# A change to a kernel

A Trainium2 kernel in Tile for eight cores. Each change is traced through the code before it is run; then its result is given, and at the end why.

## The inputs

From the reference program:

~~~python
D_MODEL = 1024
BATCH = 1
SEQ = 256
DEPTH = 1
POOL_WIDTH = D_MODEL // 2
POOL_WINDOWS = (2, 4, 8, 16)
POOL_GROUPS = len(POOL_WINDOWS)
POOL_GROUP_DIM = POOL_WIDTH // POOL_GROUPS
HEAD_DIM = 64
ATTN_WIDTH = D_MODEL - POOL_WIDTH
ATTN_HEADS = ATTN_WIDTH // HEAD_DIM
MIX_WIDTH = POOL_WIDTH + ATTN_WIDTH
MOBA_BLOCK = 256
MOBA_TOPK = 3
Q_CHUNK = 128
ROPE_THETA = 10000.0
MEM_LEN = 256
XATTN_HEADS = 4
XATTN_HEAD_DIM = D_MODEL // XATTN_HEADS
D_FF = 2816
CONV_WIDTH = 3
EPS = 1e-6
kernel_name = 'hybrid_pool_moba_xattn_convffn'
_drawn_inputs = setup_float32
def setup_float32(seed: int = 0) -> dict:
    key = jax.random.key(0)
    ks = jax.random.split(key, 24)
    f32 = jnp.float32
    def nrm(k, shape, scale):
        return jax.random.normal(k, shape, f32) * scale
    def gain(k, shape):
        return 1.0 + 0.1 * jax.random.normal(k, shape, f32)
    L = DEPTH
    return {
        'x': jax.random.normal(ks[0], (BATCH, SEQ, D_MODEL), f32),
        'mem': jax.random.normal(ks[1], (BATCH, MEM_LEN, D_MODEL), f32),
        'norm_mix_g': gain(ks[2], (L, D_MODEL)),
        'w_in': nrm(ks[3], (L, D_MODEL, POOL_WIDTH + 3 * ATTN_WIDTH), D_MODEL ** -0.5),
        'pool_w': nrm(ks[4], (L, POOL_GROUPS, POOL_GROUP_DIM, POOL_GROUP_DIM), POOL_GROUP_DIM ** -0.5),
        'pool_scale': gain(ks[5], (L, POOL_WIDTH)),
        'q_norm_g': gain(ks[6], (L, HEAD_DIM)),
        'k_norm_g': gain(ks[7], (L, HEAD_DIM)),
        'w_out': nrm(ks[8], (L, MIX_WIDTH, D_MODEL), MIX_WIDTH ** -0.5),
        'norm_xattn_g': gain(ks[9], (L, D_MODEL)),
        'norm_mem_g': gain(ks[10], (L, D_MODEL)),
        'w_xq': nrm(ks[11], (L, D_MODEL, D_MODEL), D_MODEL ** -0.5),
        'w_xkv': nrm(ks[12], (L, D_MODEL, 2 * D_MODEL), D_MODEL ** -0.5),
        'xq_norm_g': gain(ks[13], (L, XATTN_HEAD_DIM)),
        'xk_norm_g': gain(ks[14], (L, XATTN_HEAD_DIM)),
        'w_xo': nrm(ks[15], (L, D_MODEL, D_MODEL), D_MODEL ** -0.5),
        'norm_ffn_g': gain(ks[16], (L, D_MODEL)),
        'w_up': nrm(ks[17], (L, D_MODEL, 2 * D_FF), D_MODEL ** -0.5),
        'conv_w': nrm(ks[18], (L, CONV_WIDTH, 2 * D_FF), CONV_WIDTH ** -0.5),
        'conv_b': nrm(ks[19], (L, 2 * D_FF), 0.01),
        'w_down': nrm(ks[20], (L, D_FF, D_MODEL), D_FF ** -0.5),
    }
def setup_float32(seed=0):
    import zlib
    import numpy as np
    out = dict(_drawn_inputs(seed))
    spreads = {}
    factors = {'q_norm_g': 4.457,
     'k_norm_g': 4.672,
     'norm_xattn_g': 5.819,
     'norm_mem_g': 4.079,
     'xq_norm_g': 5.522,
     'xk_norm_g': 5.912,
     'conv_b': 28.457,
     'norm_ffn_g': 2.77}
    for name, (base, spread) in spreads.items():
        noise = np.random.default_rng([zlib.crc32(name.encode()), seed]).standard_normal(out[name].shape)
        drawn = base * np.exp(spread * noise) if base else spread * noise
        out[name] = __import__('jax').numpy.asarray(drawn.astype(out[name].dtype))
    for name, factor in factors.items():
        out[name] = (out[name] * factor).astype(out[name].dtype)
    return out
def setup_inputs():
    return {k: jnp.asarray(v).astype(jnp.bfloat16) for k, v in setup_float32(0).items()}
~~~

## The kernel

This version passes the check below. Parts that the changes do not touch are left out, as marked.

~~~python
import ml_dtypes
import numpy as np
import concourse.bass as bass
from concourse import mybir
BF = mybir.dt.bfloat16
HF = mybir.dt.float16
F32 = mybir.dt.float32
AF = mybir.ActivationFunctionType
OP = mybir.AluOpType
AX = mybir.AxisListType
EPS = 1e-6
ALL = ("core_a", "core_b", "hbm")
QUAD = ("core_a", "core_b")
def input_shard_spec():
    return {
        "w_out": (None, None, ALL),
        "w_xo": (None, None, ALL),
        "w_down": (None, None, ALL),
        "w_xq": (None, None, QUAD),
        "norm_xattn_g": (None, ALL),
        "norm_ffn_g": (None, ALL),
    }
def _constants():
    ident = np.eye(128, dtype=np.float32)
    q, k = np.arange(128)[:, None], np.arange(128)[None, :]
    causal = np.where(k <= q, 0.0, -1e30).astype(np.float32)
    swap = np.zeros((128, 128), np.float32)
    sums = np.zeros((128, 128), np.float32)
# ... lines 29 to 36 left out
    inv = (np.float32(10000.0) ** (-np.arange(32, dtype=np.float32) / np.float32(32))).astype(np.float32)
    ang = (pos[None, :] * inv[np.arange(128) % 32][:, None]).astype(np.float32)
    cs = np.concatenate([np.cos(ang), np.sin(ang)], axis=1)
# ... lines 40 to 52 left out
def kernel(tc, ins, outs):
# ... lines 54 to 62 left out
    def gate(dma, inst):
        tc.add_manual_dep(
            dma.ins,
            inst.ins.name,
            mybir.DependencyInfo(mybir.DependencyClass.Sync, mybir.DependencyReason.DATA),
            reason="load order",
        )
# ... lines 70 to 73 left out
    ):
        T = lambda name, shape, dt=BF: sb.tile(shape, dt, name=name)
        W = lambda name, shape, dt=F32: pw.tile(shape, dt, name=name, tag="w")
        pool_own, pool_g = T("pool_own", [64, 256], HF), T("pool_g", [64, 8, 256], HF)
        att_own, att_g = T("att_own", [64, 256], HF), T("att_g", [64, 8, 256], HF)
# ... lines 79 to 88 left out
        x_sb = [T(f"x_sb{t}", [128, 1024]) for t in range(2)]
        m_sb = [T(f"m_sb{t}", [128, 1024]) for t in range(2)]
        ca, cb, cs = T("ca", [128, 256]), T("cb", [128, 384]), T("cs", [128, 512], HF)
        ident, causal = ca[:, 0:128], ca[:, 128:256]
        swap, sums, causal_t = cb[:, 0:128], cb[:, 128:256], cb[:, 256:384]
# ... lines 94 to 101 left out
        own = nc.tensor.snap(ppe * 128)
        wqk, wvu = T("wqk", [128, 8, 128]), T("wvu", [128, 8, 128])
        w_in = ins["w_in"][0].rearrange("(p k) n -> p k n", k=8)
        def load_in(dst, c0):
            nc.sync.dma_start(out=dst, in_=w_in[:, :, bass.ds(c0, dst.shape[2])])
        load_in(wqk[:, :, 0:64], pid * 64 + 512)
# ... lines 108 to 114 left out
        band = T("band", [128, 2, 256])
# ... lines 116 to 125 left out
        wkv = T("wkv", [128, 2, 8, 256])
        w_xkv = ins["w_xkv"][0].rearrange("(p k) n -> p k n", k=8)
        wq = T("wq", [128, 8, 256])
        sel = T("sel", [128, 2], F32)
        crow = T("crow", [8, 352])
        def load_kv(j):
            return [nc.sync.dma_start(out=wkv[:, j], in_=w_xkv[:, :, bass.ds(grp * 256 + 1024 * j, 256)])]
        def load_q():
            return [nc.sync.dma_start(out=wq[:], in_=ins["w_xq"][0].rearrange("(k p) n -> p k n", k=8))]
        def load_small():
            res = [nc.sync.dma_start(out=sel[:], in_=sel_d[bass.ds(pid % 2, 1), :].to_broadcast([128, 2]))]
            for v in range(2):
                cols = bass.ds(pid * 352 + 2816 * v, 352)
                res.append(nc.sync.dma_start(out=crow[3 * v : 3 * v + 3], in_=ins["conv_w"][0][:, cols]))
                res.append(nc.sync.dma_start(out=crow[6 + v : 7 + v], in_=ins["conv_b"][:, cols]))
            return res
        load_kv(0)
        load_small()
        gm, gmem = T("gm", [128, 8]), T("gmem", [128, 8])
# ... lines 145 to 147 left out
        gxq, gxk = T("gxq", [128, 2]), T("gxk", [128, 2])
        gp = nc.gpsimd
        gp.dma_start(out=gm[:], in_=ins["norm_mix_g"][0].rearrange("(p k) -> p k", k=8))
        gp.dma_start(out=gqk[0:64], in_=ins["q_norm_g"][0].unsqueeze(1))
        gp.dma_start(out=gqk[64:128], in_=ins["k_norm_g"][0].unsqueeze(1))
        gp.dma_start(out=gmem[:], in_=ins["norm_mem_g"][0].rearrange("(p k) -> p k", k=8))
        gp.dma_start(out=pscale[:], in_=ins["pool_scale"][0].rearrange("(g p) -> p g", g=4))
        gp.dma_start(out=g_x[:], in_=ins["norm_xattn_g"][0].unsqueeze(1))
        gp.dma_start(out=gxq[:], in_=ins["xq_norm_g"][0].rearrange("(p k) -> p k", k=2))
        gp.dma_start(out=gxk[:], in_=ins["xk_norm_g"][0].rearrange("(p k) -> p k", k=2))
        gp.dma_start(out=g_f[:], in_=ins["norm_ffn_g"][0].unsqueeze(1))
        wxo = T("wxo", [128, 4, 2, 128])
        wu = T("wu", [128, 8, 704])
        wd = T("wd", [118, 8, 3, 128])
        def load_xo():
            return [
                nc.sync.dma_start(
                    out=wxo[:].rearrange("p h a n -> p h (a n)"),
                    in_=ins["w_xo"][0].rearrange("(h p a) n -> p h (a n)", h=4, a=2),
                )
            ]
        def load_up(k0, k1, vs=(0, 1)):
            w_up = ins["w_up"][0].rearrange("(k p) n -> p k n", k=8)
            return [
                nc.sync.dma_start(
                    out=wu[:, k0:k1, v * 352 : v * 352 + 352],
                    in_=w_up[:, k0:k1, bass.ds(pid * 352 + 2816 * v, 352)],
                )
                for v in vs
            ]
        def load_down():
            w_dn = ins["w_down"][0].rearrange("(R q) n -> q R n", R=8)
            rows = ins["w_down"][0].rearrange("(R q) n -> R (q n)", R=8)
# ... lines 181 to 190 left out
        V, A, PE = nc.vector, nc.scalar, nc.tensor
# ... lines 192 to 194 left out
        ones_c, ones_q = T("ones_c", [128, 1]), T("ones_q", [128, 1])
        ones_b, ones_k = T("ones_b", [128, 64]), T("ones_k", [128, 128])
# ... lines 197 to 199 left out
        eps_c = T("eps_c", [128, 1], F32)
# ... lines 201 to 211 left out
        ):
            sems = list(cc.sems)
            def send(dst, src, pattern="R p f -> S p R f"):
                s = sems.pop(0)
                n = cc.remote_dma_broadcast_einops(dst[:], src[:], remote_sem=s, repeat=pattern)
                cc.wait_inc(s, n, acquire=[dst[:]])
            heat = pb.tile([128, 512], F32, name="heat")
            def keep_warm(n):
                for _ in range(n):
                    PE.matmul(heat[:], lhsT=warm[:, 0:128], rhs=warm[:], start=True, stop=True)
            junk, junk_v = T("junk", [128, 1024]), T("junk_v", [128, 1024])
            F = lambda name, shape: T(name, shape, F32)
            def rms_scale(name, pa, pv, ms, rr, c):
                V.scalar_tensor_tensor(
                    out=ms[:, c], in0=pa[:, c], scalar=1.0 / 1024, in1=pv[:, c], op0=OP.mult, op1=OP.add
                )
                A.activation(rr[:, c], ms[:, c], AF.Ln, bias=eps_c[:])
                A.activation(rr[:, c], rr[:, c], AF.Exp, scale=-0.5)
            def row_fix(name, rr, ex):
                rb, fix, inv = T(name + "b", [128, 2]), F(name + "c", [128, 2]), F(name + "i", [128, 2])
                V.tensor_copy(rb[:], rr[:])
                V.reciprocal(inv[:], rr[:])
                V.tensor_tensor(out=inv[:], in0=inv[:], in1=rb[:], op=OP.mult)
                V.reciprocal(fix[:], inv[:])
                for dst, n in ex:
                    V.scalar_tensor_tensor(out=dst, in0=inv[:], scalar=n * EPS, in1=inv[:], op0=OP.mult, op1=OP.mult)
                return fix
            def scaled_transposes(src, dg, t):
                tps = [W("tp", [128, 4, 128]) for _ in range(2)]
                for h, i, k in ((0, 0, 5), (0, 1, 6), (0, 2, 7), (1, 0, 0), (1, 1, 1), (1, 2, 2), (1, 3, 3), (0, 3, 4)):
                    PE.matmul(
                        tps[h][:, i],
                        lhsT=src[t][:].rearrange("q (p k) -> q k p", k=8)[:, k, :],
                        rhs=dg[:, t],
                        start=i == 0,
                        stop=True,
                        skip_group_check=True,
                    )
                return tps
            def evac(dst, tps, g, gf, t):
                c = slice(t * 128, t * 128 + 128)
                V.tensor_tensor(
                    out=dst[:, 0:4, c], in0=tps[1][:], in1=g[:, 0:4].unsqueeze(2).to_broadcast([128, 4, 128]), op=OP.mult
                )
                for k in range(5, 8):
                    A.activation(dst[:, k, c], tps[0][:, k - 5], AF.Copy, scale=gf[:, k : k + 1])
                V.tensor_scalar(dst[:, 4, c], tps[0][:, 3], gf[:, 4:5], None, op0=OP.mult)
            ma, mv, msm, rm = F("ma", [128, 2]), F("mv", [128, 2]), F("msm", [128, 2]), F("rm", [128, 2])
            def mem_squares(t):
                c = slice(t, t + 1)
                A.activation(junk[:, 0:512], m_sb[t][:, 0:512], AF.Square, accum_out=ma[:, c])
                V.scalar_tensor_tensor(
                    out=junk_v[:, 0:512],
                    in0=m_sb[t][:, 512:1024],
                    scalar=1.0 / 1024,
                    in1=m_sb[t][:, 512:1024],
                    op0=OP.mult,
                    op1=OP.mult,
                    accum_out=mv[:, c],
                )
            keep_warm(10)
            xT, mT = T("xT", [128, 8, 256], HF), T("mT", [128, 8, 256], HF)
            pa, pv, msx, rx = F("pa", [128, 2]), F("pv", [128, 2]), F("msx", [128, 2]), F("rx", [128, 2])
            dx, dm = T("dx", [128, 2, 128]), T("dm", [128, 2, 128])
            gmf, gmemf, gqkf = F("gmf", [128, 8]), F("gmemf", [128, 8]), F("gqkf", [128, 1])
            for t in range(2):
                c = slice(t, t + 1)
                A.activation(junk[:, 0:512], x_sb[t][:, 0:512], AF.Square, accum_out=pa[:, c])
                V.scalar_tensor_tensor(
                    out=junk_v[:, 0:512],
                    in0=x_sb[t][:, 512:1024],
                    scalar=1.0 / 1024,
                    in1=x_sb[t][:, 512:1024],
# ... lines 285 to 288 left out
            for t in range(2):
                rms_scale("x", pa, pv, msx, rx, slice(t, t + 1))
            V.tensor_copy(gmf[:], gm[:])
            gp.tensor_copy(gqkf[:], gqk[:])
            gp.tensor_copy(gmemf[:], gmem[:])
            gp.tensor_copy(ident_h[:], ident)
            gp.tensor_copy(ident_f[:], ident)
            tps = {}
            for t in range(2):
                V.tensor_scalar(dx[:, t], ident, rx[:, t : t + 1], None, op0=OP.mult)
                tps[t] = scaled_transposes(x_sb, dx, t)
            pr = W("pr", [128, 256])
            for t in range(2):
                c = slice(t * 128, t * 128 + 128)
                evac(xT, tps[t], gm, gmf, t)
                for k in range(8):
                    PE.matmul(
                        pr[:, c],
                        lhsT=wqk[:, k],
                        rhs=xT[:, k, c],
                        start=k == 0 and t == 0,
                        stop=k == 7,
                        skip_group_check=True,
                    )
            ex2 = T("ex2", [128, 2, 2])
            st, ro = W("st", [64, 2, 256]), W("ro", [64, 2, 256])
            sq, fq = T("sq", [128, 256]), F("fq", [64, 2, 256])
            t1, t2 = T("t1", [128, 256], HF), T("t2", [128, 256], HF)
            qkT = T("qkT", [64, 2, 256], HF)
            vu = W("vu", [128, 2, 128])
            def vu_matmuls(t):
                for k in range(8):
                    PE.matmul(
                        vu[:, t],
                        lhsT=xT[:, k, t * 128 : t * 128 + 128],
                        rhs=wvu[:, k],
                        start=k == 0,
                        stop=k == 7,
                    )
            for t in range(2):
                c = slice(t * 128, t * 128 + 128)
                A.activation(sq[:, c], pr[:, c], AF.Square)
                if t == 1:
                    vu_matmuls(0)
                V.scalar_tensor_tensor(
                    out=t1[:, c], in0=pr[:, c], scalar=gqkf[:], in1=cs[:, c], op0=OP.mult, op1=OP.mult
                )
                V.scalar_tensor_tensor(
                    out=t2[:, c],
                    in0=pr[:, c],
                    scalar=gqkf[:],
                    in1=cs[:, 256 + t * 128 : 384 + t * 128],
                    op0=OP.mult,
                    op1=OP.mult,
                )
                if t == 0:
                    fixx = row_fix("rx", rx, ((ex2[:, :, 0], 64.0), (ex2[:, :, 1], 1.0)))
                for a in range(2):
                    PE.matmul(
                        st[:, a, c],
                        lhsT=sums[:, a * 64 : a * 64 + 64],
                        rhs=sq[:, c],
                        start=t == 0 and a == 0,
                        stop=False,
                        skip_group_check=True,
                    )
                for a in range(2):
                    PE.matmul(
                        st[:, a, c],
                        lhsT=ex2[:, t, a : a + 1].to_broadcast([128, 64]),
                        rhs=ident,
                        start=False,
                        stop=True,
                        skip_group_check=True,
                    )
                for a in range(2):
                    for i, (mat, src) in enumerate(((ident, t1), (swap, t2))):
                        PE.matmul(
                            ro[:, a, c],
                            lhsT=mat[:, a * 64 : a * 64 + 64],
                            rhs=src[:, c],
                            start=t == 0 and a == 0 and i == 0,
                            stop=i == 1,
                            skip_group_check=True,
                        )
                A.activation(fq[:, :, c], st[:, :, c], AF.Ln)
                A.activation(fq[:, :, c], fq[:, :, c], AF.Exp, scale=-0.5)
                V.tensor_tensor(out=qkT[:, :, c], in0=ro[:, :, c], in1=fq[:, :, c], op=OP.mult)
            sq_, sk_ = W("s_q", [128, 384]), W("s_k", [128, 384])
            for dst, m in ((sq_, causal), (sk_, causal_t)):
                for i in (0, 256):
                    PE.matmul(
                        dst[:, i : i + 128], lhsT=ident, rhs=m, start=i == 0, stop=False, skip_group_check=True
                    )
            vu_matmuls(1)
            kw = dict(start=False, skip_group_check=True)
            PE.matmul(sq_[:, 0:128], lhsT=qkT[:, 0, 0:128], rhs=qkT[:, 1, 0:128], stop=True, **kw)
            PE.matmul(sq_[:, 128:384], lhsT=qkT[:, 0, 128:256], rhs=qkT[:, 1], stop=True, **kw)
            PE.matmul(sk_[:, 0:256], lhsT=qkT[:, 1, 0:128], rhs=qkT[:, 0], stop=False, **kw)
            PE.matmul(sk_[:, 256:384], lhsT=qkT[:, 1, 128:256], rhs=qkT[:, 0, 128:256], stop=False, **kw)
            vs, ub = T("vs", [128, 2, 64], HF), T("ub", [128, 2, 64], HF)
            for t in range(2):
                A.activation(ub[:, t], vu[:, t, 64:128], AF.Copy, scale=fixx[:, t : t + 1])
            for t in range(2):
                A.activation(vs[:, t], vu[:, t, 0:64], AF.Copy, scale=fixx[:, t : t + 1])
            nb = T("nb", [128, 2])
            V.reduce_max(nb[:, 0:1], sq_[:, 0:128], axis=AX.X, negate=True)
            V.reduce_max(nb[:, 1:2], sq_[:, 128:384], axis=AX.X, negate=True)
            pd = W("pd", [64, 256])
            PE.matmul(pd[:], lhsT=ub[:, 0], rhs=band[:, 0], start=True, stop=False, skip_group_check=True)
            PE.matmul(pd[:, 128:256], lhsT=ub[:, 1], rhs=band[:, 1, 128:256], stop=True, **kw)
            for i, t in enumerate((0, 1, 1)):
                PE.matmul(
                    sk_[:, i * 128 : i * 128 + 128],
                    lhsT=nb[:, t : t + 1].to_broadcast([128, 128]),
                    rhs=ident,
                    stop=True,
                    **kw,
                )
            sc = F("sc", [128, 2])
            A.activation(sc[:], msx[:], AF.Ln, bias=1.0)
            A.activation(sc[:], sc[:], AF.Exp, scale=-0.5)
            V.tensor_copy(pool_own[:], pd[:])
            send(pool_g, pool_own)
            mem_squares(0)
            pT = T("pT", [128, 384])
            A.activation(pT[:, 0:128], sk_[:, 0:128], AF.Exp)
            A.activation(pT[:, 128:384], sk_[:, 128:384], AF.Exp)
            mem_squares(1)
            rms_scale("m", ma, mv, msm, rm, slice(0, 2))
            ov = W("ov", [64, 2, 256])
            rec = F("rec", [64, 256])
            for i in range(2):
                PE.matmul(
                    ov[:, i, 0:128],
                    lhsT=vs[:, 0] if i == 0 else ones_b[:],
                    rhs=pT[:, 0:128],
                    start=i == 0,
                    stop=True,
                    skip_group_check=True,
                )
            for i in (1, 0):
                for j in range(2):
                    PE.matmul(
                        ov[:, i, 128:256],
                        lhsT=vs[:, j] if i == 0 else ones_b[:],
                        rhs=pT[:, 128 + 128 * j : 256 + 128 * j],
                        start=False,
                        stop=j == 1,
                        skip_group_check=True,
                    )
            for c in (slice(0, 128), slice(128, 256)):
                A.activation(rec[:, c], ov[:, 1, c], AF.Ln)
                A.activation(rec[:, c], rec[:, c], AF.Exp, scale=-1.0)
            for t in range(2):
                V.tensor_scalar(dm[:, t], ident, rm[:, t : t + 1], None, op0=OP.mult)
            ev = V.tensor_tensor(out=att_own[:], in0=ov[:, 0], in1=rec[:], op=OP.mult)
            for d in load_kv(1) + load_q():
                gate(d, ev)
            send(att_g, att_own)
# ... lines 449 to 451 left out
            pws = T("pws", [128, 4, 128], HF)
# ... lines 453 to 459 left out
            wm = T("wm", [64, 8, 128], HF)
            for h in range(2):
                wmp = W("wmp", [64, 4, 128])
                for i in range(4):
                    R = 4 * h + i
# ... lines 465 to 473 left out
            scb, sc2, scr = F("scb", [128, 2, 128]), F("sc2", [128, 2]), T("scr", [128, 2])
            V.tensor_copy(scr[:], sc[:])
            scp = W("scp", [128, 2, 128])
            for t in range(2):
                PE.matmul(
                    scp[:, t], lhsT=scr[:, t : t + 1].to_broadcast([128, 128]), rhs=ident, start=True, stop=True
                )
            A.copy(scb[:], scp[:])
            V.scalar_tensor_tensor(out=sc2[:], in0=scr[:], scalar=EPS, in1=scr[:], op0=OP.mult, op1=OP.mult)
            V.tensor_tensor(out=sc2[:], in0=sc2[:], in1=sel[:], op=OP.mult)
            x12 = pb.tile([128, 256], F32, name="x12")
            for t in range(2):
                PE.matmul(
                    x12[:, t * 128 : t * 128 + 128],
                    lhsT=x_sb[t][:, bass.ds(own, 128)],
                    rhs=ident,
                    start=t == 0,
                    stop=False,
                    skip_group_check=True,
                )
            mtp = [scaled_transposes(m_sb, dm, t) for t in range(2)]
            for R in range(8):
                PE.matmul(x12[:], lhsT=wm[:, R], rhs=pool_g[:, R], stop=False, **kw)
            for t in range(2):
                evac(mT, mtp[t], gmem, gmemf, t)
            exb = T("exb", [128, 2])
            fixm = row_fix("rm", rm, ((exb[:], 1.0),))
# ... lines 501 to 509 left out
            for a in range(2):
                for k in range(8):
                    PE.matmul(
                        kp[:, a],
                        lhsT=wkv[:, 0, k].rearrange("p (d a) -> p a d", a=2)[:, a, :],
# ... lines 515 to 519 left out
            for t in range(2):
                PE.matmul(
                    st1[:, t : t + 1], lhsT=sq1[:, t * 128 : t * 128 + 128], rhs=ones_c[:], start=True, stop=True
                )
# ... lines 524 to 527 left out
            ksq, kf = T("ksq", [128, 2, 256]), F("kf", [128, 256])
            A.activation(ksq[:], kp[:], AF.Square)
            kst = W("kst", [128, 256])
            for t in range(2):
                PE.matmul(
                    kst[:, t * 128 : t * 128 + 128],
# ... lines 534 to 544 left out
            V.scalar_tensor_tensor(
                out=gxx[:], in0=gxq[:], scalar=1.0 / 16, in1=gxk[:], op0=OP.mult, op1=OP.mult
            )
# ... lines 548 to 552 left out
            def values(t):
                vp = W("vp", [128, 256])
                for k in range(8):
                    PE.matmul(
                        vp[:], lhsT=mT[:, k, t * 128 : t * 128 + 128], rhs=wkv[:, 1, k], start=k == 0, stop=k == 7
                    )
                return vp
# ... lines 560 to 593 left out
            for t in range(2):
                A.activation(vb[:, t], vps[t][:], AF.Copy, scale=fixm[:, t : t + 1])
# ... lines 596 to 658 left out
            rb = T("rb", [128, 2, 128], F32)
            def up_matmuls(i):
                j, v, n = i // 2, i % 2, sizes[i]
                ups[i] = W("up", [118, 256])
                for k in range(8):
                    mm = nc.tensor.matmul(
                        ups[i][0:n],
                        lhsT=wu[:, k, v * 352 + j : v * 352 + 352 : 3],
                        rhs=x2_g[:, k],
                        start=k == 0,
                        stop=k == 7,
                    )
            def conv(i):
                j, v, n = i // 2, i % 2, sizes[i]
                u = uu[0:n, i]
# ... lines 674 to 677 left out
                for a in range(3):
# ... lines 679 to 684 left out
                    )
            def glu(j):
                n = sizes[2 * j]
                sg = T(f"sg{j}", [118, 256])
# ... lines 689 to 698 left out
            yp = {}
            def down(j, ts=(0, 1)):
                n = sizes[2 * j]
                for t in ts:
                    for R in range(8):
                        nc.tensor.matmul(
                            yp[t][:],
                            lhsT=a_g[j][0:n, R, t * 128 : t * 128 + 128],
                            rhs=wd[0:n, R, j],
                            start=False,
                            stop=j == 2 and R == 7,
                        )
# ... lines 711 to 755 left out
~~~

## The check

Each version is built for the chip and then run in the instruction-level simulator with its race detector on. The run must end, and the outputs must be finite and agree with the reference within bounds. A version can fail by a data race, a semaphore race, a deadlock, NaN or inf, wrong values, a read of memory that it has not written, or a refusal by the build. The simulator fills memory that was never written with NaN and refuses most reads of bytes that still belong to an earlier tile. Tile gives a tile its slot at its first write; tiles of one tag take their slots in the order in which the code first writes them, while other ready work may be reordered; a deadlock over slots is found when the kernel is built.

## Change 1, to the kernel above

~~~diff
--- before.py
+++ after.py
@@ -219,66 +219,20 @@
             def keep_warm(n):
                 for _ in range(n):
                     PE.matmul(heat[:], lhsT=warm[:, 0:128], rhs=warm[:], start=True, stop=True)
-            junk, junk_v = T("junk", [128, 1024]), T("junk_v", [128, 1024])
+            junk, junk_v = T("junk", [128, 1024]), T("junk_v", [128, 512])
             F = lambda name, shape: T(name, shape, F32)
-            def rms_scale(name, pa, pv, ms, rr, c):
-                V.scalar_tensor_tensor(
-                    out=ms[:, c], in0=pa[:, c], scalar=1.0 / 1024, in1=pv[:, c], op0=OP.mult, op1=OP.add
-                )
-                A.activation(rr[:, c], ms[:, c], AF.Ln, bias=eps_c[:])
-                A.activation(rr[:, c], rr[:, c], AF.Exp, scale=-0.5)
-            def row_fix(name, rr, ex):
-                rb, fix, inv = T(name + "b", [128, 2]), F(name + "c", [128, 2]), F(name + "i", [128, 2])
-                V.tensor_copy(rb[:], rr[:])
-                V.reciprocal(inv[:], rr[:])
-                V.tensor_tensor(out=inv[:], in0=inv[:], in1=rb[:], op=OP.mult)
-                V.reciprocal(fix[:], inv[:])
-                for dst, n in ex:
-                    V.scalar_tensor_tensor(out=dst, in0=inv[:], scalar=n * EPS, in1=inv[:], op0=OP.mult, op1=OP.mult)
-                return fix
-            def scaled_transposes(src, dg, t):
-                tps = [W("tp", [128, 4, 128]) for _ in range(2)]
-                for h, i, k in ((0, 0, 5), (0, 1, 6), (0, 2, 7), (1, 0, 0), (1, 1, 1), (1, 2, 2), (1, 3, 3), (0, 3, 4)):
-                    PE.matmul(
-                        tps[h][:, i],
-                        lhsT=src[t][:].rearrange("q (p k) -> q k p", k=8)[:, k, :],
-                        rhs=dg[:, t],
-                        start=i == 0,
-                        stop=True,
-                        skip_group_check=True,
-                    )
-                return tps
-            def evac(dst, tps, g, gf, t):
-                c = slice(t * 128, t * 128 + 128)
-                V.tensor_tensor(
-                    out=dst[:, 0:4, c], in0=tps[1][:], in1=g[:, 0:4].unsqueeze(2).to_broadcast([128, 4, 128]), op=OP.mult
-                )
-                for k in range(5, 8):
-                    A.activation(dst[:, k, c], tps[0][:, k - 5], AF.Copy, scale=gf[:, k : k + 1])
-                V.tensor_scalar(dst[:, 4, c], tps[0][:, 3], gf[:, 4:5], None, op0=OP.mult)
-            ma, mv, msm, rm = F("ma", [128, 2]), F("mv", [128, 2]), F("msm", [128, 2]), F("rm", [128, 2])
-            def mem_squares(t):
-                c = slice(t, t + 1)
-                A.activation(junk[:, 0:512], m_sb[t][:, 0:512], AF.Square, accum_out=ma[:, c])
-                V.scalar_tensor_tensor(
-                    out=junk_v[:, 0:512],
-                    in0=m_sb[t][:, 512:1024],
-                    scalar=1.0 / 1024,
-                    in1=m_sb[t][:, 512:1024],
-                    op0=OP.mult,
-                    op1=OP.mult,
-                    accum_out=mv[:, c],
-                )
+            kw = dict(start=False, skip_group_check=True)
+            first = dict(start=True, skip_group_check=True)
+            tl = [slice(0, 128), slice(128, 256)]
             keep_warm(10)
-            xT, mT = T("xT", [128, 8, 256], HF), T("mT", [128, 8, 256], HF)
             pa, pv, msx, rx = F("pa", [128, 2]), F("pv", [128, 2]), F("msx", [128, 2]), F("rx", [128, 2])
-            dx, dm = T("dx", [128, 2, 128]), T("dm", [128, 2, 128])
+            dx = T("dx", [128, 2, 128])
             gmf, gmemf, gqkf = F("gmf", [128, 8]), F("gmemf", [128, 8]), F("gqkf", [128, 1])
             for t in range(2):
                 c = slice(t, t + 1)
                 A.activation(junk[:, 0:512], x_sb[t][:, 0:512], AF.Square, accum_out=pa[:, c])
                 V.scalar_tensor_tensor(
-                    out=junk_v[:, 0:512],
+                    out=junk_v[:],
                     in0=x_sb[t][:, 512:1024],
                     scalar=1.0 / 1024,
                     in1=x_sb[t][:, 512:1024],
@@ -286,169 +240,136 @@
                     op1=OP.mult,
                     accum_out=pv[:, c],
                 )
-            for t in range(2):
-                rms_scale("x", pa, pv, msx, rx, slice(t, t + 1))
-            V.tensor_copy(gmf[:], gm[:])
+                V.scalar_tensor_tensor(
+                    out=msx[:, c], in0=pa[:, c], scalar=1.0 / 1024, in1=pv[:, c], op0=OP.mult, op1=OP.add
+                )
+            for t in range(2):
+                c = slice(t, t + 1)
+                A.activation(rx[:, c], msx[:, c], AF.Ln, bias=eps_c[:])
+                A.activation(rx[:, c], rx[:, c], AF.Exp, scale=-0.5)
+                V.tensor_scalar(dx[:, t], ident, rx[:, c], None, op0=OP.mult)
+                if t == 0:
+                    V.tensor_copy(gmf[:], gm[:])
             gp.tensor_copy(gqkf[:], gqk[:])
+            rxb, inv, fixx = T("rxb", [128, 2]), F("inv", [128, 2]), F("fixx", [128, 2])
+            inv2, ex2 = F("inv2", [128, 2]), T("ex2", [128, 2, 2])
+            gp.tensor_copy(rxb[:], rx[:])
+            gp.tensor_scalar(inv[:], msx[:], EPS, 0.5, op0=OP.add, op1=OP.pow)
+            gp.tensor_tensor(out=inv[:], in0=inv[:], in1=rxb[:], op=OP.mult)
+            gp.tensor_tensor(out=inv2[:], in0=inv[:], in1=inv[:], op=OP.mult)
+            gp.tensor_scalar(ex2[:, :, 0], inv2[:], 64.0 * EPS, None, op0=OP.mult)
+            gp.tensor_scalar(ex2[:, :, 1], inv2[:], EPS, None, op0=OP.mult)
+            gp.tensor_scalar(fixx[:], inv[:], -1.0, None, op0=OP.pow)
             gp.tensor_copy(gmemf[:], gmem[:])
             gp.tensor_copy(ident_h[:], ident)
             gp.tensor_copy(ident_f[:], ident)
+            xT = T("xT", [128, 8, 256], HF)
             tps = {}
             for t in range(2):
-                V.tensor_scalar(dx[:, t], ident, rx[:, t : t + 1], None, op0=OP.mult)
-                tps[t] = scaled_transposes(x_sb, dx, t)
-            pr = W("pr", [128, 256])
-            for t in range(2):
-                c = slice(t * 128, t * 128 + 128)
-                evac(xT, tps[t], gm, gmf, t)
+                tps[t] = [W("tp", [128, 4, 128]) for _ in range(3)]
+                for h, i, k in ((0, 0, 5), (0, 1, 6), (0, 2, 7), (1, 0, 0), (1, 1, 1), (1, 2, 2), (1, 3, 3), (2, 0, 4)):
+                    PE.matmul(
+                        tps[t][h][:, i],
+                        lhsT=x_sb[t][:].rearrange("q (p k) -> q k p", k=8)[:, k, :],
+                        rhs=dx[:, t],
+                        start=i == 0,
+                        stop=True,
+                        skip_group_check=True,
+                    )
+            pr = {}
+            for t in range(2):
+                V.tensor_tensor(
+                    out=xT[:, 0:4, tl[t]],
+                    in0=tps[t][1][:],
+                    in1=gm[:, 0:4].unsqueeze(2).to_broadcast([128, 4, 128]),
+                    op=OP.mult,
+                )
+                V.tensor_scalar(xT[:, 4, tl[t]], tps[t][2][:, 0], gmf[:, 4:5], None, op0=OP.mult)
+                for k in range(5, 8):
+                    A.activation(xT[:, k, tl[t]], tps[t][0][:, k - 5], AF.Copy, scale=gmf[:, k : k + 1])
+                pr[t] = W("pr", [128, 128])
+                for i, k in enumerate((5, 0, 1, 6, 2, 3, 4, 7)):
+                    PE.matmul(pr[t][:], lhsT=wqk[:, k], rhs=xT[:, k, tl[t]], start=i == 0, stop=i == 7)
+            vu = W("vu", [128, 2, 128])
+            def vu_matmuls(t):
                 for k in range(8):
-                    PE.matmul(
-                        pr[:, c],
-                        lhsT=wqk[:, k],
-                        rhs=xT[:, k, c],
-                        start=k == 0 and t == 0,
-                        stop=k == 7,
-                        skip_group_check=True,
-                    )
-            ex2 = T("ex2", [128, 2, 2])
-            st, ro = W("st", [64, 2, 256]), W("ro", [64, 2, 256])
+                    PE.matmul(vu[:, t], lhsT=xT[:, k, tl[t]], rhs=wvu[:, k], start=k == 0, stop=k == 7)
             sq, fq = T("sq", [128, 256]), F("fq", [64, 2, 256])
             t1, t2 = T("t1", [128, 256], HF), T("t2", [128, 256], HF)
             qkT = T("qkT", [64, 2, 256], HF)
-            vu = W("vu", [128, 2, 128])
-            def vu_matmuls(t):
-                for k in range(8):
-                    PE.matmul(
-                        vu[:, t],
-                        lhsT=xT[:, k, t * 128 : t * 128 + 128],
-                        rhs=wvu[:, k],
-                        start=k == 0,
-                        stop=k == 7,
-                    )
-            for t in range(2):
-                c = slice(t * 128, t * 128 + 128)
-                A.activation(sq[:, c], pr[:, c], AF.Square)
+            st, ro = {}, {}
+            for t in range(2):
+                c = tl[t]
+                A.activation(sq[:, c], pr[t][:], AF.Square)
+                for dst, off in ((t1, 0), (t2, 256)):
+                    V.scalar_tensor_tensor(
+                        out=dst[:, c],
+                        in0=pr[t][:],
+                        scalar=gqkf[:],
+                        in1=cs[:, off + t * 128 : off + t * 128 + 128],
+                        op0=OP.mult,
+                        op1=OP.mult,
+                    )
+            for t in range(2):
+                c = tl[t]
                 if t == 1:
                     vu_matmuls(0)
-                V.scalar_tensor_tensor(
-                    out=t1[:, c], in0=pr[:, c], scalar=gqkf[:], in1=cs[:, c], op0=OP.mult, op1=OP.mult
-                )
-                V.scalar_tensor_tensor(
-                    out=t2[:, c],
-                    in0=pr[:, c],
-                    scalar=gqkf[:],
-                    in1=cs[:, 256 + t * 128 : 384 + t * 128],
-                    op0=OP.mult,
-                    op1=OP.mult,
-                )
-                if t == 0:
-                    fixx = row_fix("rx", rx, ((ex2[:, :, 0], 64.0), (ex2[:, :, 1], 1.0)))
+                st[t], ro[t] = W("st", [64, 2, 128]), W("ro", [64, 2, 128])
                 for a in range(2):
                     PE.matmul(
-                        st[:, a, c],
-                        lhsT=sums[:, a * 64 : a * 64 + 64],
-                        rhs=sq[:, c],
-                        start=t == 0 and a == 0,
+                        st[t][:, a],
+                        lhsT=ex2[:, t, a : a + 1].to_broadcast([128, 64]),
+                        rhs=ident,
+                        start=a == 0,
                         stop=False,
                         skip_group_check=True,
                     )
                 for a in range(2):
-                    PE.matmul(
-                        st[:, a, c],
-                        lhsT=ex2[:, t, a : a + 1].to_broadcast([128, 64]),
-                        rhs=ident,
-                        start=False,
-                        stop=True,
-                        skip_group_check=True,
-                    )
-                for a in range(2):
-                    for i, (mat, src) in enumerate(((ident, t1), (swap, t2))):
+                    PE.matmul(st[t][:, a], lhsT=sums[:, a * 64 : a * 64 + 64], rhs=sq[:, c], stop=True, **kw)
+                for i, (mat, src) in enumerate(((ident, t1), (swap, t2))):
+                    for a in range(2):
                         PE.matmul(
-                            ro[:, a, c],
+                            ro[t][:, a],
                             lhsT=mat[:, a * 64 : a * 64 + 64],
                             rhs=src[:, c],
-                            start=t == 0 and a == 0 and i == 0,
+                            start=a == 0 and i == 0,
                             stop=i == 1,
                             skip_group_check=True,
                         )
-                A.activation(fq[:, :, c], st[:, :, c], AF.Ln)
+                A.activation(fq[:, :, c], st[t][:], AF.Ln)
                 A.activation(fq[:, :, c], fq[:, :, c], AF.Exp, scale=-0.5)
-                V.tensor_tensor(out=qkT[:, :, c], in0=ro[:, :, c], in1=fq[:, :, c], op=OP.mult)
-            sq_, sk_ = W("s_q", [128, 384]), W("s_k", [128, 384])
-            for dst, m in ((sq_, causal), (sk_, causal_t)):
-                for i in (0, 256):
-                    PE.matmul(
-                        dst[:, i : i + 128], lhsT=ident, rhs=m, start=i == 0, stop=False, skip_group_check=True
-                    )
             vu_matmuls(1)
-            kw = dict(start=False, skip_group_check=True)
-            PE.matmul(sq_[:, 0:128], lhsT=qkT[:, 0, 0:128], rhs=qkT[:, 1, 0:128], stop=True, **kw)
-            PE.matmul(sq_[:, 128:384], lhsT=qkT[:, 0, 128:256], rhs=qkT[:, 1], stop=True, **kw)
-            PE.matmul(sk_[:, 0:256], lhsT=qkT[:, 1, 0:128], rhs=qkT[:, 0], stop=False, **kw)
-            PE.matmul(sk_[:, 256:384], lhsT=qkT[:, 1, 128:256], rhs=qkT[:, 0, 128:256], stop=False, **kw)
             vs, ub = T("vs", [128, 2, 64], HF), T("ub", [128, 2, 64], HF)
             for t in range(2):
                 A.activation(ub[:, t], vu[:, t, 64:128], AF.Copy, scale=fixx[:, t : t + 1])
             for t in range(2):
                 A.activation(vs[:, t], vu[:, t, 0:64], AF.Copy, scale=fixx[:, t : t + 1])
             nb = T("nb", [128, 2])
-            V.reduce_max(nb[:, 0:1], sq_[:, 0:128], axis=AX.X, negate=True)
-            V.reduce_max(nb[:, 1:2], sq_[:, 128:384], axis=AX.X, negate=True)
+            pT = T("pT", [128, 384])
+            s_q, s_k, ov = {}, {}, {}
+            for t in range(2):
+                c, n = tl[t], 128 * t
+                V.tensor_tensor(out=qkT[:, :, c], in0=ro[t][:], in1=fq[:, :, c], op=OP.mult)
+                s_q[t], s_k[t] = W("s_q", [128, n + 128]), W("s_k", [128, n + 128])
+                PE.matmul(s_q[t][:, n : n + 128], lhsT=ident, rhs=causal, stop=False, **first)
+                PE.matmul(s_k[t][:, n : n + 128], lhsT=ident, rhs=causal_t, stop=False, **first)
+                PE.matmul(s_q[t][:], lhsT=qkT[:, 0, c], rhs=qkT[:, 1, 0 : n + 128], stop=True, **kw)
+                for j in range(t + 1):
+                    PE.matmul(s_k[t][:, tl[j]], lhsT=qkT[:, 1, tl[j]], rhs=qkT[:, 0, c], stop=False, **kw)
+                V.reduce_max(nb[:, t : t + 1], s_q[t][:], axis=AX.X, negate=True)
             pd = W("pd", [64, 256])
-            PE.matmul(pd[:], lhsT=ub[:, 0], rhs=band[:, 0], start=True, stop=False, skip_group_check=True)
+            PE.matmul(pd[:], lhsT=ub[:, 0], rhs=band[:, 0], stop=False, **first)
             PE.matmul(pd[:, 128:256], lhsT=ub[:, 1], rhs=band[:, 1, 128:256], stop=True, **kw)
-            for i, t in enumerate((0, 1, 1)):
-                PE.matmul(
-                    sk_[:, i * 128 : i * 128 + 128],
-                    lhsT=nb[:, t : t + 1].to_broadcast([128, 128]),
-                    rhs=ident,
-                    stop=True,
-                    **kw,
-                )
-            sc = F("sc", [128, 2])
-            A.activation(sc[:], msx[:], AF.Ln, bias=1.0)
-            A.activation(sc[:], sc[:], AF.Exp, scale=-0.5)
-            V.tensor_copy(pool_own[:], pd[:])
-            send(pool_g, pool_own)
-            mem_squares(0)
-            pT = T("pT", [128, 384])
-            A.activation(pT[:, 0:128], sk_[:, 0:128], AF.Exp)
-            A.activation(pT[:, 128:384], sk_[:, 128:384], AF.Exp)
-            mem_squares(1)
-            rms_scale("m", ma, mv, msm, rm, slice(0, 2))
-            ov = W("ov", [64, 2, 256])
-            rec = F("rec", [64, 256])
-            for i in range(2):
-                PE.matmul(
-                    ov[:, i, 0:128],
-                    lhsT=vs[:, 0] if i == 0 else ones_b[:],
-                    rhs=pT[:, 0:128],
-                    start=i == 0,
-                    stop=True,
-                    skip_group_check=True,
-                )
-            for i in (1, 0):
-                for j in range(2):
-                    PE.matmul(
-                        ov[:, i, 128:256],
-                        lhsT=vs[:, j] if i == 0 else ones_b[:],
-                        rhs=pT[:, 128 + 128 * j : 256 + 128 * j],
-                        start=False,
-                        stop=j == 1,
-                        skip_group_check=True,
-                    )
-            for c in (slice(0, 128), slice(128, 256)):
-                A.activation(rec[:, c], ov[:, 1, c], AF.Ln)
-                A.activation(rec[:, c], rec[:, c], AF.Exp, scale=-1.0)
-            for t in range(2):
-                V.tensor_scalar(dm[:, t], ident, rm[:, t : t + 1], None, op0=OP.mult)
-            ev = V.tensor_tensor(out=att_own[:], in0=ov[:, 0], in1=rec[:], op=OP.mult)
-            for d in load_kv(1) + load_q():
-                gate(d, ev)
-            send(att_g, att_own)
             pwp = W("pwp", [128, 4, 128], BF)
             for j in range(4):
                 PE.transpose(pwp[:, j], pool_w[:, j], ident)
+            for t in range(2):
+                for j in range(t + 1):
+                    PE.matmul(
+                        s_k[t][:, tl[j]], lhsT=nb[:, t : t + 1].to_broadcast([128, 128]), rhs=ident, stop=True, **kw
+                    )
+            V.tensor_copy(pool_own[:], pd[:])
+            send(pool_g, pool_own)
             pws = T("pws", [128, 4, 128], HF)
             for j in range(4):
                 V.tensor_tensor(
@@ -457,6 +378,28 @@
                     in1=pscale[:].unsqueeze(2).to_broadcast([128, 4, 32]),
                     op=OP.mult,
                 )
+            rec = F("rec", [64, 256])
+            for t in range(2):
+                A.activation(pT[:, 128 * t : 256 * t + 128], s_k[t][:], AF.Exp)
+                ov[t] = W("ov", [64, 2, 128])
+                for i in (1, 0):
+                    for j in range(t + 1):
+                        PE.matmul(
+                            ov[t][:, i],
+                            lhsT=vs[:, j] if i == 0 else ones_b[:],
+                            rhs=pT[:, 128 * (t + j) : 128 * (t + j) + 128],
+                            start=i == 1 and j == 0,
+                            stop=j == t,
+                            skip_group_check=True,
+                        )
+            for t in range(2):
+                c = tl[t]
+                A.activation(rec[:, c], ov[t][:, 1], AF.Ln)
+                A.activation(rec[:, c], rec[:, c], AF.Exp, scale=-1.0)
+                ev = V.tensor_tensor(out=att_own[:, c], in0=ov[t][:, 0], in1=rec[:, c], op=OP.mult)
+            for d in load_kv(1) + load_q():
+                gate(d, ev)
+            send(att_g, att_own)
             wm = T("wm", [64, 8, 128], HF)
             for h in range(2):
                 wmp = W("wmp", [64, 4, 128])
@@ -471,33 +414,32 @@
                         skip_group_check=True,
                     )
                 A.copy(wm[:, 4 * h : 4 * h + 4], wmp[:])
-            scb, sc2, scr = F("scb", [128, 2, 128]), F("sc2", [128, 2]), T("scr", [128, 2])
-            V.tensor_copy(scr[:], sc[:])
+            sc, scr, sc2 = F("sc", [128, 2]), T("scr", [128, 2]), F("sc2", [128, 2])
+            A.activation(sc[:], msx[:], AF.Ln, bias=1.0)
+            A.activation(scr[:], sc[:], AF.Exp, scale=-0.5)
+            scb = F("scb", [128, 2, 128])
             scp = W("scp", [128, 2, 128])
+            x12 = pb.tile([128, 256], F32, name="x12")
+            for t in range(2):
+                PE.matmul(x12[:, tl[t]], lhsT=x_sb[t][:, bass.ds(own, 128)], rhs=ident, start=t == 0, stop=False, skip_group_check=True)
+            mT = T("mT", [128, 8, 256])
+            mtp = [W("mtp", [128, 8, 128], BF) for _ in range(2)]
+            for t in range(2):
+                for k in range(8):
+                    PE.transpose(mtp[t][:, k], m_sb[t][:].rearrange("q (p k) -> q k p", k=8)[:, k, :], ident)
             for t in range(2):
                 PE.matmul(
-                    scp[:, t], lhsT=scr[:, t : t + 1].to_broadcast([128, 128]), rhs=ident, start=True, stop=True
+                    scp[:, t], lhsT=scr[:, t : t + 1].to_broadcast([128, 128]), rhs=ident, start=t == 0, stop=True,
+                    skip_group_check=True,
                 )
             A.copy(scb[:], scp[:])
-            V.scalar_tensor_tensor(out=sc2[:], in0=scr[:], scalar=EPS, in1=scr[:], op0=OP.mult, op1=OP.mult)
-            V.tensor_tensor(out=sc2[:], in0=sc2[:], in1=sel[:], op=OP.mult)
-            x12 = pb.tile([128, 256], F32, name="x12")
-            for t in range(2):
-                PE.matmul(
-                    x12[:, t * 128 : t * 128 + 128],
-                    lhsT=x_sb[t][:, bass.ds(own, 128)],
-                    rhs=ident,
-                    start=t == 0,
-                    stop=False,
-                    skip_group_check=True,
-                )
-            mtp = [scaled_transposes(m_sb, dm, t) for t in range(2)]
+            V.tensor_copy(mT[:, :, 0:128], mtp[0][:])
+            A.copy(mT[:, :, 128:256], mtp[1][:])
             for R in range(8):
                 PE.matmul(x12[:], lhsT=wm[:, R], rhs=pool_g[:, R], stop=False, **kw)
-            for t in range(2):
-                evac(mT, mtp[t], gmem, gmemf, t)
-            exb = T("exb", [128, 2])
-            fixm = row_fix("rm", rm, ((exb[:], 1.0),))
+            wkh = T("wkh", [128, 8, 256], HF)
+            for k in range(8):
+                V.tensor_scalar(wkh[:, k], wkv[:, 0, k], gmemf[:, k : k + 1], None, op0=OP.mult)
             for R in range(8):
                 PE.matmul(x12[:], lhsT=wo_a[:, R], rhs=att_g[:, R], stop=R == 7, **kw)
             V.scalar_tensor_tensor(
@@ -511,26 +453,32 @@
                 for k in range(8):
                     PE.matmul(
                         kp[:, a],
-                        lhsT=wkv[:, 0, k].rearrange("p (d a) -> p a d", a=2)[:, a, :],
+                        lhsT=wkh[:, k].rearrange("p (d a) -> p a d", a=2)[:, a, :],
                         rhs=mT[:, k],
                         start=k == 0,
                         stop=k == 7,
                     )
             st1 = W("st1", [128, 2])
             for t in range(2):
-                PE.matmul(
-                    st1[:, t : t + 1], lhsT=sq1[:, t * 128 : t * 128 + 128], rhs=ones_c[:], start=True, stop=True
-                )
+                PE.matmul(st1[:, t : t + 1], lhsT=sq1[:, tl[t]], rhs=ones_c[:], start=True, stop=True)
             ev = V.tensor_copy(s1_own[:], st1[:])
             for d in load_xo() + load_up(0, 4) + load_up(4, 8):
                 gate(d, ev)
             send(s1_g, s1_own)
+            ssm, msm, rm = F("ssm", [128, 2]), F("msm", [128, 2]), F("rm", [128, 2])
+            exb = T("exb", [128, 2])
+            for t in range(2):
+                A.activation(junk[:], m_sb[t][:], AF.Square, accum_out=ssm[:, t : t + 1])
+            V.tensor_scalar(msm[:], ssm[:], 1.0 / 1024, EPS, op0=OP.mult, op1=OP.add)
+            V.tensor_scalar(exb[:], msm[:], EPS, None, op0=OP.mult)
             ksq, kf = T("ksq", [128, 2, 256]), F("kf", [128, 256])
             A.activation(ksq[:], kp[:], AF.Square)
+            A.activation(rm[:], msm[:], AF.Ln)
+            A.activation(rm[:], rm[:], AF.Exp, scale=-0.5)
             kst = W("kst", [128, 256])
             for t in range(2):
                 PE.matmul(
-                    kst[:, t * 128 : t * 128 + 128],
+                    kst[:, tl[t]],
                     lhsT=exb[:, t : t + 1].to_broadcast([128, 128]),
                     rhs=ident,
                     start=t == 0,
@@ -542,20 +490,21 @@
             A.activation(kf[:], kst[:], AF.Ln)
             A.activation(kf[:], kf[:], AF.Exp, scale=-0.5)
             gxx = F("gxx", [128, 2])
-            V.scalar_tensor_tensor(
-                out=gxx[:], in0=gxq[:], scalar=1.0 / 16, in1=gxk[:], op0=OP.mult, op1=OP.mult
-            )
+            V.scalar_tensor_tensor(out=gxx[:], in0=gxq[:], scalar=1.0 / 16, in1=gxk[:], op0=OP.mult, op1=OP.mult)
+            V.scalar_tensor_tensor(out=sc2[:], in0=scr[:], scalar=EPS, in1=scr[:], op0=OP.mult, op1=OP.mult)
+            V.tensor_tensor(out=sc2[:], in0=sc2[:], in1=sel[:], op=OP.mult)
             kT, vb = T("kT", [128, 2, 256], HF), T("vb", [128, 2, 256], HF)
             for a in range(2):
                 V.scalar_tensor_tensor(
                     out=kT[:, a], in0=kp[:, a], scalar=gxx[:, a : a + 1], in1=kf[:], op0=OP.mult, op1=OP.mult
                 )
+            wvh = T("wvh", [128, 8, 256], HF)
+            for k in range(8):
+                V.tensor_scalar(wvh[:, k], wkv[:, 1, k], gmemf[:, k : k + 1], None, op0=OP.mult)
             def values(t):
                 vp = W("vp", [128, 256])
                 for k in range(8):
-                    PE.matmul(
-                        vp[:], lhsT=mT[:, k, t * 128 : t * 128 + 128], rhs=wkv[:, 1, k], start=k == 0, stop=k == 7
-                    )
+                    PE.matmul(vp[:], lhsT=mT[:, k, tl[t]], rhs=wvh[:, k], start=k == 0, stop=k == 7)
                 return vp
             qT, sqx = T("qT", [128, 2, 128], HF), T("sqx", [128, 2, 128])
             for a in range(2):
@@ -592,7 +541,7 @@
             px = T("px", [128, 256], HF)
             nc.scalar.activation(px[:], sx[:], AF.Exp, bias=mxx[:], scale=ax[:], accum_out=smx[:])
             for t in range(2):
-                A.activation(vb[:, t], vps[t][:], AF.Copy, scale=fixm[:, t : t + 1])
+                A.activation(vb[:, t], vps[t][:], AF.Copy, scale=rm[:, t : t + 1])
             nc.vector.reciprocal(smx[:], smx[:])
             nc.vector.tensor_scalar(px[:], px[:], smx[:], None, op0=OP.mult)
             pxp = W("pxp", [128, 2, 128], HF)
~~~

### Trace

1. Hunks, in the diff's order.
 - Preamble: `junk_v` shrinks to [128, 512]. The helpers `rms_scale`, `row_fix`, `scaled_transposes`, `evac` and `mem_squares` go, with `dm`. `kw`, `first` and `tl` are defined early.
 - x statistics: `msx` is computed in the first loop, then Ln, Exp and `dx` per t. GpSimd computes `rxb`, `inv`, `inv2`, `ex2`, `fixx`, with `OP.pow`.
 - Transposes of x: three `tp` tiles per t, tag "w". `pr`, `st`, `ro`, `s_q`, `s_k` and `ov` become per-t tiles.
 - The `pwp` transposes move before the `nb` matmuls. `att_own` is written in halves.
 - mem: raw `PE.transpose` into `mtp` (BF, PSUM), copied to a BF `mT`. The gain moves into `wkh` and `wvh`.
 - `scr` is written by ScalarE. `sc2` moves later. `ssm`, `msm`, `exb` and `rm` come after the s1 send. `vb` is scaled by `rm`.

2. Does the smaller `junk_v` overflow? The printed writer is `out=junk_v[:]` with 512-wide inputs `x_sb[t][:, 512:1024]`. The other printed writer, `mem_squares`, is removed with its calls. It fits.

3. Is the x statistic the same? `msx = pa/1024 + pv`, with pv already carrying 1/1024. `rx = exp(-0.5 ln(msx+eps))`. `dx` is BF, so its diagonal is rx rounded to BF, which is what `rxb` holds. The old `inv` was rb/rr; the new one is `(msx + EPS) pow 0.5` times rxb, the same number near 1. `ex2` gets 64·EPS·inv² and EPS·inv². `fixx = inv pow -1`. Bases are positive, so pow gives no NaN.

4. Are those GpSimd operands legal? All are SBUF operands of [128, 2], which avoids the PSUM that the Trainium skill (PSUM page) closes to GpSimd. Each step reads the partitions its own core wrote, and Tile adds the waits. Whether pow is accepted on this engine the Trainium skill does not say; this remains a small build risk.

5. Are the `tp` indices right? (0,0,5), (0,1,6), (0,2,7) feed `tps[t][0][:, k - 5]`. (1,i,i) feeds `tps[t][1]` for k 0..3. (2,0,4) feeds `tps[t][2][:, 0]`. Only written quarters are read. `start=i == 0` occurs once per tile, at its first matmul; later quarters find clear bits and overwrite. `pr[t]` starts at k=5 and stops at k=7, every k once, after all of xT for that t is written.

6. Do `st` and `ro` accumulate properly? For st, a=0 with `start=a == 0` clears the bank on 64 partitions; a=1 finds clear bits and overwrites; the two `sums` matmuls then add. For ro, only (i=0, a=0) starts; a=1 overwrites; the i=1 pair adds. Each t has its own bank, so t=1's start cannot clear t=0's bits. `vu_matmuls(1)` clears the bits of vu's bank, but half 0 is already complete and its data stays.

7. Attention, t=0: n=0, `s_q` and `s_k` are [128, 128], causal in 0:128 with start, then qk adds. t=1: n=128, tiles [128, 256]; causal goes in 128:256 with start, and qk over 0:256 overwrites 0:128 and adds in 128:256. `s_k[1][:, tl[0]]` holds keys 0 against queries 1, and `tl[1]` holds keys 1. The nb matmul puts nb[q] in each column and adds. `pT` takes 0:128 and 128:384. `ov` reads columns 128·(t+j): 0, 128, 256. Its start is at i=1, j=0; i=0 then overwrites and, for t=1, adds at j=1. This matches the old block order.

8. Could slots of tag "w" deadlock? The pool's depth is left out, so four is assumed as a stress case. First writes run tp×6, pr0, pr1, st0, ro0, vu, st1, ro1, s_q0, s_k0, s_q1, s_k1, pd, pwp, ov0, ov1, wmp×2, mtp×2, scp. The tps[1] tiles wait only for tps[0]'s readers on V and A, which need no later PE tile. ro1 needs st0, released by Ln at t=0. s_q0 and s_k0 can take the slots of st1 and ro0, the latter freed by qkT at t=0. s_q1 and s_k1 take those of ro1 (qkT t=1) and vu, whose copies need only vu and fixx, or that of s_q0 after its reduce_max. At pwp the live set can be s_k0, s_k1, pd, pwp: four. The exps need nb matmuls, already possible. No cycle forms even at four.

9. `scp` is created before `mtp` but first written after it. Since slots go by first write, the order is mtp0, mtp1, scp; the mtp tiles are released by `V.tensor_copy` and `A.copy`, and the first of these does not need scp.

10. Is `mtp` legal? [128, 8, 128] BF is 2048 bytes, exactly a bank. Input, output and `ident` are BF. Each transpose writes 128 contiguous two-byte elements starting at a multiple of 256 bytes, so the aligned-pair condition in the Trainium skill (PSUM page) holds. Nothing accumulates there. VectorE and ScalarE read PSUM at BF, which that page allows.

11. Does the mem algebra survive? `mT` is now raw m transposed, k index from "(p k)", matching w_xkv's layout. `wkh = wkv[:,0,k] * gmemf[:,k]`, with p the partition, so kp is k without the row factor rm. Mean(kp²)·rm² + eps, divided by rm², is mean(kp²) + eps·msm, because msm includes EPS: `exb = msm * EPS`. The kst broadcast places exb by token column. `kT` then needs no rm. Values need it: `vb` uses `scale=rm[:, t]`, with tokens on partitions. FP16 holds products near 0.03·4. Mixed FP16/BF matmul operands occur, with the pairing reversed from the old kp.

12. First reads: `rm` is written by two activations before `vb`; `exb` before kst; `gmemf` by GpSimd before wkh; `wkv[:, 1]` by the gated load, read by wvh. The gate uses the last half's `ev`, and the load waits for no consumer of wvh. `send(att_g, att_own)` reads both halves, so it depends on both writers. The printed sends pop their sems in the same order: pool, att, s1.

13. Is `sc2` read before its new place? Its printed writes now stand after the s1 send and gxx. The lines in between are partly left out (501 to 509, 534 to 544), as are possible later uses of the removed helpers; no printed line reads sc2 there, and no guess is made.

14. Space: wkh and wvh add 4 KiB each, and junk_v and dm give back about 1.5 KiB. The printed tiles stay far below the ≈208 KiB of the Trainium skill (SBUF page), so growth is small.

15. Weighing: no step produced a fault. The riskiest new access is the chain from raw `mT` through wkh to the normalised keys, closed by `V.tensor_scalar(exb[:], msm[:], EPS, ...)` together with `scale=rm[:, t : t + 1]`. Residual doubts are pow on GpSimd, and sc2 in unseen lines. The forecast is that the version passes.

Verdict before the run: it passes the check (chance of passing: 82 in 100).

### Result

The version was refused by the build.

~~~text
AssertionError: tensor_scalar on nc.gpsimd: op0=add and op1=pow must each be one of bypass, add, subtract, mult, max, min, is_equal, is_gt, is_ge, is_le, is_lt, the Pool engine's TENSOR_SCALAR op set (neuron-cc: NCC_IXCG966 "Instruction engine check failed (Pool)"; a bit-vector op pair is a Vector-engine-only form there, NCC_IBIR766). not_equal and the bit-vector ops run on nc.vector.tensor_scalar; divide, pow, mod and abs_max on neither engine's tensor_scalar
~~~

## Trying a fix

The message refuses a `tensor_scalar` on `nc.gpsimd` with op0=add and op1=pow, because `pow` is outside the op set it lists for Pool. That is the added line `gp.tensor_scalar(inv[:], msx[:], EPS, 0.5, op0=OP.add, op1=OP.pow)`. Step 4 named pow as a risk and left it open. The `fixx` line carries the same slip with op0=pow and exponent -1.0, and the build stopped before reaching it. The message also rules `pow` out for Vector's `tensor_scalar`, so changing the engine alone is no cure. A repair has to supply the square root of msx + EPS, then 1/inv. Since `rx` already holds the inverse of that root, `V.reciprocal`, which the removed `row_fix` used, gives both. The remaining Pool operations are copies and multiplies.

~~~diff
--- before.py
+++ after.py
@@ -255,10 +255,10 @@
             inv2, ex2 = F("inv2", [128, 2]), T("ex2", [128, 2, 2])
             gp.tensor_copy(rxb[:], rx[:])
-            gp.tensor_scalar(inv[:], msx[:], EPS, 0.5, op0=OP.add, op1=OP.pow)
+            V.reciprocal(inv[:], rx[:])
             gp.tensor_tensor(out=inv[:], in0=inv[:], in1=rxb[:], op=OP.mult)
             gp.tensor_tensor(out=inv2[:], in0=inv[:], in1=inv[:], op=OP.mult)
             gp.tensor_scalar(ex2[:, :, 0], inv2[:], 64.0 * EPS, None, op0=OP.mult)
             gp.tensor_scalar(ex2[:, :, 1], inv2[:], EPS, None, op0=OP.mult)
-            gp.tensor_scalar(fixx[:], inv[:], -1.0, None, op0=OP.pow)
+            V.reciprocal(fixx[:], inv[:])
             gp.tensor_copy(gmemf[:], gmem[:])
             gp.tensor_copy(ident_h[:], ident)
~~~

No printed line uses `pow` any more, and both reciprocals take float32 SBUF tiles as `row_fix` did. The values match the passing kernel: inv is rxb/rx and fixx its reciprocal. VectorE now waits once for the Pool product, whose inputs come from `rx` and the first reciprocal, so no cycle forms. No tile is added. The remaining risk is a second fault that the build refusal hid, in the slots of tag "w" or the new mem path. Chance of passing: 82 in 100.

The patched version passed the check.

The pass confirms that `V.reciprocal` can stand in at both lines and that, beside the second `pow`, the build refusal hid no fault that this check finds; the patched version was not run on a chip. The patch cures the fault for the check. It gives up part of the move to GpSimd: two of the small operations return to VectorE, with a wait each way between the engines. ScalarE's Ln and Exp could form both values too. The two changed lines were not tested apart.

## Why change 1 failed

The rule comes from the build's message: both operations of a GpSimd tensor_scalar must belong to the Pool engine's set, and a power belongs to neither engine's. Before the change, `row_fix` formed the same values on VectorE with `V.reciprocal` and a multiplication, so no printed tensor_scalar asked for a power.

On a chip. The build refuses this version, so no program exists and nothing reaches a chip.

The trace in hindsight. Step 4 went wrong. It reached the right lines and asked whether `pow` is accepted on this engine, then left the question open as "a small build risk". Its operand check covered memory and partitions, not the operation. The printed code offered a warning: the old kernel formed these values with `V.reciprocal` and multiplications, and its visible tensor_scalar calls use only `mult`, so `OP.pow` was new in the diff, twice, with no accepted use beside it. That does not prove a refusal, but it made this the riskiest addition; step 15 instead named the chain from raw `mT` through `wkh`, which the patched version keeps and passes with.

Step 8 assumed a pool depth of four, which is not printed, so it only shows a stress case. The patched version keeps the slot order examined there.

To carry over. When a change moves arithmetic to GpSimd, check each operation of every tensor_scalar against the Pool engine's allowed set, not only its operands: by this message `pow` is outside it, and outside VectorE's tensor_scalar too, while `V.reciprocal` on a value already at hand can supply the same result.
